# A change to a kernel

A Trainium2 kernel in raw Bass. Each change is traced through the code before it is run; then its result is given, and at the end why.

## The inputs

From the reference program:

~~~python
D_MODEL = 1024
BATCH = 1
SEQ = 256
DEPTH = 2
DEC_BATCH = 8
DEC_SEQ = 1
PAST_LEN = 2048
PAGE_SIZE = 128
N_BRANCH = 4
BRANCH_W = D_MODEL // N_BRANCH
RWKV_N = 64
RWKV_H = BRANCH_W // RWKV_N
RWKV_W_LORA = 32
RWKV_A_LORA = 32
RWKV_G_LORA = 64
RWKV_COLS = 3 * BRANCH_W + RWKV_W_LORA + RWKV_A_LORA + RWKV_G_LORA
RWKV_GN_EPS = 64e-5
ML_DH = 64
ML_H = BRANCH_W // ML_DH
ML_CONV = 4
GLA_H = 4
GLA_DV = BRANCH_W // GLA_H
GLA_DK = GLA_DV // 2
GLA_LORA = 16
GLA_TAU = 16.0
RG_BLOCKS = 4
RG_BW = BRANCH_W // RG_BLOCKS
RG_CONV = 4
RG_C = 8.0
CHUNK = 64
D_FF = 2816
N_EXPERTS = 8
TOP_K = 2
N_DENSE = (DEPTH + 1) // 2
N_MOE = DEPTH // 2
DN_ALPHA = (2 * DEPTH) ** 0.25
DN_BETA = (8 * DEPTH) ** -0.25
LN_EPS = 1e-5
IN_SIZES = (
    RWKV_COLS,
    2 * BRANCH_W,
    BRANCH_W,
    BRANCH_W,
    ML_H,
    ML_H,
    GLA_H * GLA_DK,
    GLA_H * GLA_DK,
    BRANCH_W,
    BRANCH_W,
    GLA_LORA,
    BRANCH_W,
    BRANCH_W,
    N_BRANCH * D_MODEL,
)
~~~

The reference program's inputs, by name, type and shape:

~~~text
x_prompt: float32 [1, 256, 1024]
x_sample: float32 [8, 1, 1024]
state_rwkv_shift: float32 [2, 8, 896]
state_rwkv_S: float32 [2, 8, 4, 64, 64]
state_mlstm_conv: float32 [2, 8, 3, 512]
state_mlstm_C: float32 [2, 8, 4, 64, 64]
state_mlstm_n: float32 [2, 8, 4, 64]
state_mlstm_m: float32 [2, 8, 4]
state_gla_S: float32 [2, 8, 4, 32, 64]
state_rglru_conv: float32 [2, 8, 3, 256]
state_rglru_h: float32 [2, 8, 256]
w_in: float32 [2, 1024, 7320]
b_in: float32 [2, 7320]
rwkv_mu: float32 [2, 896]
rwkv_w0: float32 [2, 256]
rwkv_w_up: float32 [2, 32, 256]
rwkv_a0: float32 [2, 256]
rwkv_a_up: float32 [2, 32, 256]
rwkv_g_up: float32 [2, 64, 256]
rwkv_k_k: float32 [2, 256]
rwkv_k_a: float32 [2, 256]
rwkv_r_k: float32 [2, 4, 64]
rwkv_ln_w: float32 [2, 256]
rwkv_ln_b: float32 [2, 256]
mlstm_conv_w: float32 [2, 4, 512]
mlstm_conv_b: float32 [2, 512]
mlstm_norm_w: float32 [2, 256]
gla_alpha_up: float32 [2, 16, 128]
gla_alpha_b: float32 [2, 128]
gla_norm_w: float32 [2, 256]
rglru_conv_w: float32 [2, 4, 256]
rglru_conv_b: float32 [2, 256]
rglru_wa: float32 [2, 4, 64, 64]
rglru_ba: float32 [2, 256]
rglru_wx: float32 [2, 4, 64, 64]
rglru_bx: float32 [2, 256]
rglru_lambda: float32 [2, 256]
w_branch: float32 [2, 4, 256, 1024]
w_out: float32 [2, 1024, 1024]
ln1_g: float32 [2, 1024]
ln1_b: float32 [2, 1024]
ffn_wg: float32 [1, 1024, 2816]
ffn_wu: float32 [1, 1024, 2816]
ffn_wd: float32 [1, 2816, 1024]
moe_router: float32 [1, 1024, 8]
moe_router_b: float32 [1, 8]
moe_wg: float32 [1, 8, 1024, 2816]
moe_wu: float32 [1, 8, 1024, 2816]
moe_wd: float32 [1, 8, 2816, 1024]
ln2_g: float32 [2, 1024]
ln2_b: float32 [2, 1024]
~~~

## The kernel

This version passes the check below. Parts that the changes do not touch are left out, as marked.

~~~python
from contextlib import ExitStack
import numpy as np
import concourse.bass as bass
from concourse import mybir
F32 = mybir.dt.float32
F32R = mybir.dt.float32r
I32 = mybir.dt.int32
U32 = mybir.dt.uint32
ALU = mybir.AluOpType
ACT = mybir.ActivationFunctionType
AX_X = mybir.AxisListType.X
P = 128
D = 1024
KT = D // P
DEPTH = 2
TP, TD = 256, 8
T = TP + TD
FF = 2816
NE = 8
CH = 64
NC = TP // CH
ALPHA = (2 * DEPTH) ** 0.25
# ... lines 23 to 61 left out
PE_FILL = {"loads9": 24, "rg.conv": 114, "rg1": 450, "ml.gcol": 14, "ml.kw3": 7, "ml.abs": 1, "ml.h": 52,
    "ml.cout": 54, "gl.turned": 4, "gl.attn": 17, "gl.state": 32, "gl.y": 44, "rw.wa": 13, "rw.ops": 91,
    "rw.turned": 118, "rw.bk0": 11, "rw.l0": 29, "rw.p20": 11, "rw.p40": 5, "rw.p80": 5, "rw.q20": 17, "rw.et0": 8,
# ... lines 65 to 105 left out
    d, u, c, part = item
# ... lines 107 to 123 left out
def _const_cols():
    at = 0
    for name, n in (("ident", P), ("mean", 1), ("mean4", 1), ("ones", TP), ("tri", P), ("iota", P), ("eps", 1),
# ... lines 127 to 133 left out
def constants():
# ... lines 135 to 140 left out
    put("ident", np.eye(P))
# ... lines 142 to 160 left out
class Steps:
    def __init__(self, nc, ctx, engine, table):
        self.engine = engine
        self.first, self.count, self.sem, self.fired, self.seen = {}, {}, {}, {}, {}
        for name, n in table:
            g = self.group(name, n)
            if g not in self.sem:
                self.sem[g] = ctx.enter_context(nc.semaphore(f"{g}_{engine}"))
# ... lines 169 to 174 left out
    def step(self, name, i=0):
# ... lines 176 to 181 left out
        return self.sem[g], 1
    def at(self, name, l, i=0):
# ... lines 184 to 186 left out
        return self.sem[g], l * self.count[g] + first + i + 1
# ... lines 188 to 210 left out
DVE_TABLE = (
# ... lines 212 to 216 left out
    ("gl.turned", 1), ("gl.attn", 1), ("gl.state", 1), ("gt.dv", 1), ("gl.y", 1),
    ("rw.mixed", 1), ("gt.kv", 1), ("gt.dec", 1), ("gt.dq", 1), ("gt.dy", 1), ("n2.centred", 1),
    ("n2.var", 1), ("gt.branch", 1), ("rw.sg", 1), ("rw.rk", 1), ("rw.ksum", 1),
    ("rw.bonus", 1), ("rw.cum", 1), ("rw.ops", 1), ("rd.dx", 1), ("rd.sa", 1), ("rd.vk", 1), ("rd.dec", 1), ("rd.dr", 1),
    ("rd.dy", 1), ("rd.dout", 1), ("rw.turned", 1), ("rw.bk", 2), ("rw.l", 2),
    ("rw.q0", 2), ("rw.q1", 2), ("rw.q2", 2), ("rw.v0", 2), ("rw.e", 6),
    ("rw.z", 4), ("rw.state", 4), ("rw.y", 2), ("n0.centred", 1), ("n0.var", 1),
    ("rw.branch", 1), ("ms.sum", 4), ("mg.out", 8), ("ln.sum", 2), ("ln.shifted", 2), ("ln.centred", 2),
    ("ln.squares", 2), ("ln.var", 2), ("ln.scaled", 8), ("ln.x", 2), ("ff.hid", 11), ("ff.hl", 11), ("ff.down", 8),
)
def col(ap, n):
    return ap.unsqueeze(2).broadcast_to([ap.shape[0], ap.shape[1], n])
def mid(ap, n):
    return ap.unsqueeze(1).broadcast_to([ap.shape[0], n, ap.shape[1]])
def program(nc, A, O):
    with ExitStack() as ctx:
        where, end = {}, [SBUF_FIRST]
        def sb(name, shape, dt=F32, at=None):
            where[name] = end[0] if at is None else at
            end[0] = where[name] + -(-4 * int(np.prod(shape[1:])) // 32) * 32
            assert end[0] <= SBUF_END, (name, end[0])
            return nc.alloc_sbuf_tensor_at(name, shape, dt, offset=where[name])
        def sem(name):
            return ctx.enter_context(nc.semaphore(name))
        pe_of = Steps(nc, ctx, "pe", PE_TABLE)
        act_of = Steps(nc, ctx, "act", ACT_TABLE)
        dve_of = Steps(nc, ctx, "dve", DVE_TABLE)
        if RECORD:
            for st in (pe_of, act_of, dve_of):
                st.scratch = sem(f"rec_{st.engine}")
        act_link, dve_link, tail_link = sem("act_link"), sem("dve_link"), sem("tail_link")
        hi_done, lo_done, x_hi, x_lo = sem("hi_done"), sem("lo_done"), sem("x_hi"), sem("x_lo")
        const_in, router_in, x_in = sem("const_in"), sem("router_in"), sem("x_in")
        par_in, layer_in = sem("par_in"), sem("layer_in")
# ... lines 251 to 256 stand in the diff
        placed, place_ready, placeT_pe, placeT_ready = sem("placed"), sem("place_ready"), sem("placeT_pe"), sem("placeT_ready")
        rows_gathered, rows_kept = sem("rows_gathered"), sem("rows_kept")
        gathered, gather_kept, gather_split = sem("gathered"), sem("gather_kept"), sem("gather_split")
        weights_used, weights_hi, weights_lo = sem("weights_used"), sem("weights_hi"), sem("weights_lo")
        tanh_done, gated, hidden = sem("tanh_done"), sem("gated"), sem("hidden")
        hidden_turned, turned_hi, turned_lo = sem("hidden_turned"), sem("turned_hi"), sem("turned_lo")
        last_centred = sem("last_centred")
        down_low = sem("down_low")
        down_kept, scattered, scatter_added = sem("down_kept"), sem("scattered"), sem("scatter_added")
        XH, XL = sb("XH", [P, KT, T], F32R), sb("XL", [P, KT, T], F32R)
        slots = sb("slots", [P, SLOTS, SLOT])
        con = sb("con", [P, NCON])
        par = sb("par", [P, NPAR])
        half = sb("half", [P, NPAR])
        lora = sb("lora", [P, 256])
        alup = sb("alup", [P, P])
        rgw = sb("rgw", [P, 4, P])
        X = sb("X", [P, KT, T])
        V8 = sb("V8", [P, KT, T])
        small = sb("small", [P, 612])
        count_i = sb("count_i", [1, 4], I32)
        SQ8 = sb("SQ8", [P, KT, T])
        BIG = sb("BIG", [P, (NU + GR + KT) * T])
        SCR = sb("SCR", [P, 12416])
        slots_rounded = sb("slots_rounded", [P, SLOTS, SLOT], F32R, at=where["slots"])
        mg_rounded = sb("mg_rounded", [P, SLOT], F32R, at=where["BIG"] + 4 * (NU + GR) * T)
        gt_rounded = sb("gt_rounded", [P, SLOT], F32R, at=where["BIG"] + 4 * NU * T)
        HH, HL = sb("HH", [P, FT, T], F32R, at=where["BIG"]), sb("HL", [P, FT, T], F32R)
        FWH = sb("FWH", [P, 4, SLOT], F32R)
        assert end[0] <= where["SCR"] + 4 * 12416
        WH = sb("WH", [P, AHEAD, SLOT], F32R, at=where["BIG"])
        XEH, XEL = sb("XEH", [P, 2, KT, P], F32R), sb("XEL", [P, 2, KT, P], F32R)
        more_ring = sb("more_ring", [P, XSLOTS - MSLOTS, SLOT])
# ... lines 290 to 299 left out
        assert end[0] <= where["X"]
# ... lines 301 to 311 left out
        mA = ctx.enter_context(nc.psum_tensor("mA", [P, 4, 512], F32))
        mW = ctx.enter_context(nc.psum_tensor("mW", [P, 4, 512], F32))
        WF = mW[:, :, :].rearrange("p a b -> p (a b)")
        def C(name, n=P, rows=P):
            return con[0:rows, CC[name]:CC[name] + n]
        mean_of, mean_of_half = (C(name, 1).broadcast_to([P, P]) for name in ("mean", "mean4"))
# ... lines 318 to 348 left out
        router = sm(KT, NE)
        rbias = sm(NE)
        sq8 = SQ8[:, :, :].rearrange("p a b -> p (a b)")
# ... lines 352 to 387 left out
        DL = ar(7, T)
        LW, AA, GG, TH = DL[:, 0:2, :], DL[:, 2:4, :], DL[:, 4:6, :], DL[:, 6, :]
        KKN, K4, RKV, NRM = ar(2, T), ar(2, T), ar(2, T), ar(2, T)
        AR = ar(2, 2, 2, P)
        BT, KTL, B2, K2 = ar(2, TP), ar(2, TP), ar(2, TP), ar(2, TP)
        DW, DKA, DKN, DK4 = ar(2, TD), ar(2, TD), ar(2, TD), ar(2, TD)
        ATK, BTK, KTK, VTK = ar(2, 256), ar(2, 256), ar(2, 256), ar(2, 256)
        NB, MKS = ar(4, 256), ar(4, 256)
        VW = BIG[:, TRX * T:TRX * T + 512].rearrange("p (a b) -> p a b", a=2)
        WT = ar(2, P)
        ZZ = BIG[:, TGV * T:TGV * T + 512].rearrange("p (a b) -> p a b", a=2)
        SS = ar(2, NC + 1, 64)
        assert ar.at <= 12416, ar.at
        ar = Area(SCR, 7 * T)
        DS, DX = ar(2, TD, 64), ar(2, TD, 64)
        DY = Area(SCR)(2, TD, 64)
        dead = BIG[:, TMQ * T:TMO * T]
        ND, NO, P2, P2T = (dead[:, 512 * i:512 * i + 512].rearrange("p (a b) -> p a b", a=4) for i in range(4))
        P4, P4T, QT, ET = (sq8[:, 512 * i:512 * i + 512].rearrange("p (a b) -> p a b", a=4) for i in range(4))
        EXPS = dead[:, 0:3 * 512].rearrange("p (a b t) -> p a b t", a=3, t=TP)
        OO = V8[:, 0:6, :]
        OT = SQ8[:, 0:6, :]
        MOG, GGS = U[:, TMO:TMO + 2, :], U[:, TGG:TGG + 2, :]
        RGY = U[:, TRY:TRY + 2, :]
        GTH = U[:, TRX:TRX + 2, :]
        YW = sq8[:, 0:512].rearrange("p (a b) -> p a b", a=2)
        BRANCH = {RG: RGY, ML: MOG, GL: GGS, RW: U[:, TR:TR + 2, :]}
        HF, FTH = (V8[:, i:i + 4, :].rearrange("p (a b) t -> p a b t", a=2) for i in (0, 4))
        ar = Area(places)
        LOG, TOP = ar(3, NE), ar(3, 8)
        TIX = ar(24).bitcast(U32).rearrange("p (a b) -> p a b", a=3)
        IXF = ar(3, 8)
        TW = ar(3, 2)
# ... lines 421 to 426 stand in the diff
        ar.at += 2 * T
        PG = ar(3, P)
        ar = Area(V8[:, :, :].rearrange("p a b -> p (a b)"), 1024)
        HT, ETH = ar(2, 256), ar(2, 256)
        weights, last_user, landings, splits = [], {}, [0] * SLOTS, [0]
        class Weight:
            def __init__(self, source, slot, user, place=None):
                self.source, self.slot, self.user = source, slot, user
                self.freed = last_user.get(slot)
                last_user[slot] = user
                landings[slot] += 1
                self.landed = slot_in[slot], 16 * landings[slot]
                self.raw, self.low = slots[:, slot, :], slots_rounded[:, slot, :]
                if place is not None:
                    self.rounded, key = place
                    self.place_freed = last_user.get(key)
                    last_user[key] = user
                    self.split = splits[0]
                    splits[0] += 1
                weights.append(self)
            def hi(self, half):
                return hi_done, 2 * self.split + half + 1
            def lo(self, half):
                return lo_done, 2 * self.split + half + 1
        def hi_place(l, s):
            p = HI_PLACE[s]
            if p == "mg":
                return mg_rounded[:, :], ("mg", l)
            if p == "gt":
                return gt_rounded[:, :], ("gt", l)
            return slots_rounded[:, HI_SLOTS[l][p], :], HI_SLOTS[l][p]
        def ffn_used(i):
            p, w = divmod(i - 2 * FC, 3)
# ... lines 460 to 493 left out
        def shift_bank(l, i):
            return mA[:, numbers["out", 0, 4] % 4, 0:T] if l == i == 0 else mW[:, 0, 0:T]
        block = ctx.enter_context(nc.Block())
        STORES, DECODED = 7, 5
        def last_pair(eng):
            eng.wait_ge(rounds_known, 1)
            return eng.value_load(count_i[0:1, 0:1], min_val=NE // 2 - 1, max_val=3 * (NE // 2) - 1)
        @block.sync
        def _(sp):
            sp.dma_start(X[:, :, :], A["x"]).then_inc(x_in, 16)
# ... lines 504 to 525 left out
            with sp.Fori(0, tail) as m:
                rows = [((m + ahead) & (NE // 2 - 1)) * PAIR for ahead in range(2)]
                for j in range(XSLOTS, PAIR + XSLOTS):
                    load_expert(m, rows[ORDER[j][0]], j, ORDER[j])
            with sp.Fori(tail, tail + 1) as m:
                for j in range(XSLOTS, PAIR):
                    load_expert(m, (NE // 2 - 1) * PAIR, j, LAST_ORDER[j])
            for p in range(4):
                sp.wait_ge(*x_ready(1, 1, p))
                sp.dma_start(O["y"][:, 2 * p:2 * p + 2, :], X[:, 2 * p:2 * p + 2, :]).then_inc(state_out, 16)
# ... lines 536 to 538 left out
        def _(pool):
            for l in range(DEPTH):
# ... lines 541 to 544 left out
                for dst, src in ((lora[:, :], "lora"), (alup[:, :], "alup"), (rgw[:, :, :], "rgw"), (shift_in, "shift"),
                                 (mbuf, "mconv"), (rbuf, "rconv"), (h0, "h0"), (n0, "n0"), (m0, "m0")):
                    pool.dma_start(dst, A[src][l]).then_inc(layer_in, 16)
                if l == 0:
                    pool.dma_start(router, A["router"]).then_inc(router_in, 16)
                    pool.dma_start(rbias, A["rbias"]).then_inc(router_in, 16)
# ... lines 551 to 590 left out
        def pair_of(kind, l, i=0):
            b = numbers[kind, l, i] % 4
            assert b % 2 == 0
            return mA[:, b:b + 2, :]
        def acc(kind, l, i):
            return mA[:, numbers[kind, l, i] % 4, 0:T]
        def ff_acc(c, i):
            return (mW, mA)[c % 2][:, i, 0:T]
# ... lines 599 to 606 left out
        TURNED = WF[:, 0:1024], WF[:, 1024:2048], mA[:, 2:4, :].rearrange("p a b -> p (a b)")
        LAST_BANKS = mW[:, 2:4, 0:T], mA[:, 0:2, 0:T], mA[:, 2:4, 0:T], mW[:, 2:4, 0:T]
        def moe_scalar(act, nact):
# ... lines 610 to 634 left out
            nact.activation(YEH[:, :], X[:, 0:4, :].rearrange("p a b -> p (a b)")[:, 0:D], ACT.Copy).then_inc(down_kept, 1)
            def keep_turned(m, u, c, last=False):
# ... lines 637 to 642 left out
                nact.activation(HEH[:, b, :], mA[:, 2 + b, 0:256], ACT.Copy).then_inc(turned_hi, 1)
            def bend(m, u, c, up):
# ... lines 645 to 647 left out
                nact.activation(ETH[:, b, :], mA[:, b, 0:256], ACT.Tanh, scale=0.5).then_inc(tanh_done, 1)
# ... lines 649 to 691 left out
        def _(act):
            nact = nc.scalar
            linked = [0]
            def link(ins):
                linked[0] += 1
                ins.then_inc(act_link, 1)
                act.wait_ge(act_link, linked[0])
# ... lines 699 to 702 left out
            def round_x(half):
                tiles = slice(4 * half, 4 * half + 4)
                nact.activation(XH[:, tiles, :], X[:, tiles, :], ACT.Copy).then_inc(x_hi, 1)
# ... lines 706 to 708 left out
            for l in range(DEPTH):
# ... lines 710 to 890 left out
                def norm(i):
                    nact.activation(lam4[:, 0:1], C("eps", 1), ACT.Sqrt)
                    for n, tiles in enumerate(LAST_SQUARES if l and i else SQUARES):
# ... lines 894 to 899 left out
                        nact.activation(V8[:, tiles, :], SQ8[:, tiles, :], ACT.Square).then_inc(*act_of.step("ln.sq", 4 * i + n))
                    if l and i:
                        act.wait_ge(*pe_of.at("ln.var", l, i))
                        nact.activation(V8[:, 3, :], mW[:, 1, 0:T], ACT.Sqrt, bias=C("eps", 1)).then_inc(*act_of.step("ln.sqrt", i))
                    else:
# ... lines 905 to 907 left out
                        nact.activation(V8[:, 3, :], V8[:, 3, :], ACT.Sqrt, bias=C("eps", 1)).then_inc(*act_of.step("ln.sqrt", i))
                    for p in range(4 if l == i == 0 else 3):
                        act.wait_ge(*dve_of.at("ln.scaled", l, 4 * i + p))
                        for j in (2 * p, 2 * p + 1):
                            ins = nact.activation((XH if l == i == 0 else X)[:, j, :], SQ8[:, j, :], ACT.Identity,
# ... lines 913 to 924 left out
                    act.wait_ge(*w.landed)
                    if w.place_freed:
                        act.wait_ge(*w.place_freed)
                    nact.activation(w.rounded, w.raw, ACT.Copy).then_inc(hi_done, 2)
                if l == 0:
                    act.wait_ge(*dve_of.at("rw.branch", l))
                    act.wait_ge(decoded_out, 16 * DECODED)
                    for i in range(3):
                        round_ffn(i)
                if l == DEPTH - 1:
                    act.wait_ge(*dve_of.at("ms.sum", l, 3))
                    for j in range(AHEAD):
                        act.wait_ge(*landed(0, j))
                        nact.activation(WH[:, HI_SLOT[j], :], expert_slot(j), ACT.Copy).then_inc(weights_hi, 1)
                norm(0)
                if l == 0:
                    for c in range(FC):
                        round_ffn(2 * c + 3)
                        act.wait_ge(*pe_of.at("ff.part", l, 2 * c))
                        if c >= 2:
                            act.wait_ge(*dve_of.at("ff.hid", l, c - 2))
                        for q in range(2):
                            ins = nact.activation(FTH[:, c % 2, q, :], ff_acc(c, q), ACT.Tanh, scale=0.5)
                        ins.then_inc(*act_of.step("ff.tanh", c))
                        round_ffn(2 * c + 4)
                    for i in range(2 * FC + 3, 2 * FC + 12):
                        round_ffn(i)
                else:
                    moe_scalar(act, nact)
                norm(1)
        def split_weights(dve, v, m, j):
            dve.wait_ge(weights_hi, m * PAIR + (j + 1))
            v.tensor_tensor(expert_low(j), expert_slot(j), WH[:, HI_SLOT[j % PAIR], :].bitcast(F32), ALU.subtract)\
# ... lines 958 to 974 stand in the diff
                ins = v.tensor_tensor(TW[0:n, i, 0:1], TOP[0:n, i, 1:2], TOP[0:n, i, 0:1], SUB)
                ins.then_inc(top_known, 1)
            dve.wait_ge(top_known, 3)
            for i in range(3):
                n = P if i < 2 else TD
                i8 = C("iota", NE, n)
                v.tensor_scalar(MASK[0:n, i, :], i8, IXF[0:n, i, 0:1], None, EQ)
                ins = v.tensor_scalar(TMPE[0:n, i, :], i8, IXF[0:n, i, 1:2], None, EQ)
            link(ins)
            for i in range(3):
                n = P if i < 2 else TD
                v.tensor_tensor(MASK[0:n, i, :], MASK[0:n, i, :], TMPE[0:n, i, :], ADD).then_inc(masked, 1)
            for i in range(2):
                split_rows(i)
            dve.wait_ge(ranked, 1)
            for i in range(3):
                n = P if i < 2 else TD
                ins = v.scalar_tensor_tensor(RANK[0:n, i, 0:NE], mA[0:n, 1, NE * i:NE * i + NE], 1.0, MASK[0:n, i, :], ADD, MUL)
            link(ins)
            for i in range(3):
                n = P if i < 2 else TD
                ins = v.tensor_scalar(RANK[0:n, i, 0:NE], RANK[0:n, i, 0:NE], -1.0, None, ADD)
            link(ins)
            for k in (1, 2):
                ins = v.tensor_scalar(RANK[:, :, NE * k:NE * k + NE], RANK[:, :, 0:NE], -float(P * k), None, ADD)
            link(ins)
            def place_tokens(n):
                dve.wait_ge(rows_gathered, 2 * n)
                for i in range(3):
                    ins = v.tensor_scalar(PL[:, i, :], C("iota"), RANK[:, i, bass.ds(n, 1)], None, EQ)
                ins.then_inc(placed, 1)
            def place_gates(n):
                dve.wait_ge(placed, n + 1)
# ... lines 1008 to 1010 left out
            def turned(n, u, bank=mW[:, 2, 0:T]):
                dve.wait_ge(placeT_pe, n + 1)
                v.tensor_reduce(GSLOT[:, u:u + 1], bank, AX_X, MAX)
                v.tensor_scalar(PLT[:, u, :], bank, 0.0, None, ALU.is_gt).then_inc(placeT_ready, 1)
            def add(n, i, bank=mW[:, 2:4, 0:T]):
                dve.wait_ge(scattered, n * KT + (i + 2))
                v.tensor_tensor(SQ8[:, i:i + 2, :], SQ8[:, i:i + 2, :], bank, ADD).then_inc(scatter_added, 1)
            def keep_low(n, u):
                dve.wait_ge(down_kept, n + 1)
                v.scalar_tensor_tensor(YEL[:, :], WF[:, 0:1024], GSLOT[:, u:u + 1], YEH[:, :].bitcast(F32), MUL, SUB)\
                    .then_inc(down_low, 1)
            def split_tokens(n, u, part):
                dve.wait_ge(gather_kept, 2 * n + (part + 1))
                v.tensor_tensor(XEL[:, u, 4 * part:4 * part + 4, :], mW[:, 3 - part, :].rearrange("p (k n) -> p k n", k=4),
                                XEH[:, u, 4 * part:4 * part + 4, :].bitcast(F32), SUB).then_inc(gather_split, 1)
            place_tokens(0)
            split_rows(2)
            link(v.tensor_reduce(CNT[0:1, 0:1], mA[0:1, 1, 3 * NE:4 * NE], AX_X, MAX))
            v.tensor_scalar(CNT[0:1, 1:2], CNT[0:1, 0:1], float(P), 1.0, ALU.is_gt, ADD)
            link(v.tensor_scalar(CNT[0:1, 2:3], CNT[0:1, 0:1], float(2 * P), None, ALU.is_gt))
            link(v.tensor_tensor(CNT[0:1, 1:2], CNT[0:1, 1:2], CNT[0:1, 2:3], ADD))
            link(v.tensor_scalar(CNT[0:1, 3:4], CNT[0:1, 1:2], float(NE // 2), -1.0, MUL, ADD))
            v.tensor_copy(count_i[0:1, 0:1], CNT[0:1, 3:4]).then_inc(rounds_known, 1)
            dve.wait_ge(top_exp, 1)
            for i in range(3):
                n = P if i < 2 else TD
                link(v.tensor_scalar(TW[0:n, i, 1:2], TW[0:n, i, 0:1], 1.0, None, ADD))
                link(v.reciprocal(TW[0:n, i, 1:2], TW[0:n, i, 1:2]))
                link(v.tensor_tensor(TW[0:n, i, 0:1], TW[0:n, i, 0:1], TW[0:n, i, 1:2], MUL))
                i8 = C("iota", NE, n)
                v.tensor_scalar(GATE[0:n, i, 0:NE], i8, IXF[0:n, i, 0:1], TW[0:n, i, 1:2], EQ, MUL)
                link(v.tensor_scalar(LOG[0:n, i, :], i8, IXF[0:n, i, 1:2], TW[0:n, i, 0:1], EQ, MUL))
                ins = v.tensor_tensor(GATE[0:n, i, 0:NE], GATE[0:n, i, 0:NE], LOG[0:n, i, :], ADD)
            link(ins)
# ... lines 1045 to 1053 stand in the diff
            def split_turned(m, u, c):
                b = (FC * u + c) % 2
                dve.wait_ge(turned_hi, (2 * m + u) * FC + (c + 1))
                v.tensor_tensor(HEL[:, b, :], mA[:, 2 + b, 0:256], HEH[:, b, :].bitcast(F32), SUB).then_inc(turned_lo, 1)
            def gate(m, u, c):
                b, g = (FC * u + c) % 2, (2 * m + u) * FC + (c + 1)
                dve.wait_ge(tanh_done, g)
                v.scalar_tensor_tensor(ETH[:, b, :], ETH[:, b, :], 1.0, mA[:, b, 0:256], ADD, MUL).then_inc(gated, 1)
                dve.wait_ge(gated, g)
                dve.wait_ge(hidden_turned, g)
                v.tensor_tensor(HT[:, b, :], ETH[:, b, :], mA[:, b, 256:512], MUL).then_inc(hidden, 1)
            for c in range(2):
                split_weights(dve, v, 0, FIRST + 2 * c)
                gate(0, 0, c)
                if c:
                    split_turned(0, 0, 0)
                split_weights(dve, v, 0, FIRST + 2 * c + 1)
            tail = last_pair(dve)
            def experts(m, last):
                for u in range(2):
                    n = 2 * m + u
                    more = not (last and u)
                    for c, items in chunk_steps(u, last):
                        x = next_chunk(u, c) + (1,)
                        up = pos(x, last) if x in items else -1
                        ahead = [j for j in (pos(item, last) + AHEAD for item in items) if more or j < PAIR]
                        if 3 <= c < 7:
                            add(n, 2 * (c - 3))
                        if c == 7 and more:
                            place_tokens(n + 1)
                            place_gates(n + 1)
                        if c == 9 and more:
                            turned(n + 1, 1 - u)
# ... lines 1087 to 1107 left out
            for i in range(0, KT, 2):
                add(tail * 2 + 2, i, LAST_BANKS[i // 2])
                if i == 2:
                    dve.wait_ge(scatter_added, tail * 8 + 11)
                    v.tensor_tensor(V8[:, 0:2, :], SQ8[:, 0:2, :], SQ8[:, 2:4, :], ADD).then_inc(*dve_of.step("ln.sum", 1))
            dve.wait_ge(scatter_added, tail * 8 + 13)
        @block.vector
        def _(dve):
            v = nc.vector
            linked = [0, 0]
            def link(ins):
                linked[0] += 1
                links[0] += 1
                own = linked[0]
                ins.then_inc(dve_link, 1)
                between[0](f"link{links[0]}")
                dve.wait_ge(dve_link, own)
# ... lines 1125 to 1148 left out
            def unit():
                return C("i64", 64).unsqueeze(1).unsqueeze(1).broadcast_to([P, 2, TD, 64])
# ... lines 1151 to 1311 left out
            def split_x(n, h):
                tiles = slice(4 * h, 4 * h + 4)
                dve.wait_ge(x_hi, 3 * n + h + 1)
                v.tensor_tensor(XL[:, tiles, :], X[:, tiles, :], XH[:, tiles, :].bitcast(F32), SUB).then_inc(x_lo, 1)
            for l in range(DEPTH):
# ... lines 1317 to 1385 left out
                v.tensor_tensor_scan(row(0), C("ones", TP, 4), f[:, 0:TP], 0.0, MUL, ADD)
# ... lines 1387 to 1433 left out
                link(v.tensor_tensor_scan(GB, C("reset", TP), la[:, 0:TP], 0.0, MUL, ADD))
# ... lines 1435 to 1453 left out
                done(v.tensor_copy(GKT, mW[:, 1, 0:256].rearrange("p (a b) -> p a b", a=2)), "gl.turned")
# ... lines 1455 to 1464 left out
                for e in range(2):
                    ins = v.tensor_tensor(GKV[:, e::2, :], mW[:, e, :].rearrange("p (c n) -> p c n", c=2), mid(C("gm", 256), 2), MUL)
# ... lines 1467 to 1515 left out
                for j in range(2):
                    ins = v.tensor_tensor_scan(RKV[:, j, 0:TP], C("reset", TP), LW[:, j, 0:TP], 0.0, MUL, ADD)
# ... lines 1518 to 1544 left out
                done(v.memset(SS[:, :, 0, :], 0.0), "rw.turned")
                for g in range(2):
# ... lines 1547 to 1550 left out
                    v.tensor_tensor(NB, WF[:, 0:1024].rearrange("p (h t) -> p h t", h=4), mid(C("mb", 256), 4), MUL)
                    done(v.tensor_tensor(MKS, WF[:, 1024:2048].rearrange("p (h t) -> p h t", h=4), mid(C("mk", 256), 4), MUL),
# ... lines 1553 to 1555 left out
                    for e in range(2):
                        m2 = mW[:, e, 0:256].rearrange("p (h t) -> p h t", h=2)
                        v.tensor_tensor(ND[:, 2 * e:2 * e + 2, :], m2, mid(C("ml16"), 2), MUL)
                        v.tensor_tensor(NO[:, 2 * e:2 * e + 2, :], m2, mid(C("mlo"), 2), MUL)
                    v.tensor_tensor(QT, NB[:, :, 0:P], mid(C("ident"), 4), ADD)
# ... lines 1561 to 1605 left out
                def finish(n, i, kind, name):
                    halves = [slice(0, 4), slice(4, 8)]
                    if i == 4:
                        dve.wait_ge(*pe_of.at("ln.mean", l, n))
                        v.tensor_tensor(SQ8[:, halves[0], :], SQ8[:, halves[0], :], mid(mW[:, 0, 0:T], 4), SUB)\
                            .then_inc(*dve_of.step("ln.centred", n))
                        done(v.scalar_tensor_tensor(SQ8[:, halves[1], :], X[:, halves[1], :], 2 * ALPHA, mid(mW[:, 0, 0:T], 4),
                                                    MUL, SUB), "ln.shifted", n)
                    dve.wait_ge(*pe_of.at(name, l, i))
                    if i < 4:
                        done(v.scalar_tensor_tensor(SQ8[:, i, :], X[:, i, :], 2 * ALPHA, acc(kind, l, i), MUL, ADD), name, i)
                    else:
                        done(v.tensor_tensor(SQ8[:, i, :], SQ8[:, i, :], acc(kind, l, i), ADD), name, i)
                    if i in (1, 2):
                        link(v.tensor_tensor(V8[:, 0, :], V8[:, 0, :] if i == 2 else SQ8[:, 0, :], SQ8[:, i, :], ADD))
                    if i == 3:
                        v.tensor_tensor(V8[:, 0, :], V8[:, 0, :], SQ8[:, i, :], ADD).then_inc(*dve_of.step("ln.sum", n))
# ... lines 1623 to 1626 left out
                    if i == 5:
                        link(v.tensor_tensor(V8[:, 1, :], SQ8[:, 4, :], SQ8[:, 5, :], ADD))
# ... lines 1629 to 1631 left out
                    if i == 6:
                        v.tensor_tensor(V8[:, 1, :], V8[:, 1, :], SQ8[:, 6, :], ADD)
# ... lines 1634 to 1649 left out
                def norm(i):
                    pairs = [slice(2 * p, 2 * p + 2) for p in range(4)]
                    def centre(p):
                        return v.tensor_tensor(SQ8[:, pairs[p], :], SQ8[:, pairs[p], :], mid(shift_bank(l, i), 2), SUB)
                    def scale(p):
                        v.tensor_tensor(SQ8[:, pairs[p], :], SQ8[:, pairs[p], :], mid(V8[:, 3, :], 2), MUL)\
                            .then_inc(*dve_of.step("ln.scaled", 4 * i + p))
                    def shape(p):
                        for j in (2 * p, 2 * p + 1):
                            ins = v.tensor_scalar(X[:, j, :], SQ8[:, j, :], pc(f"ln{i + 1}g", j), pc(f"ln{i + 1}b", j), MUL, ADD)
# ... lines 1660 to 1676 left out
                    if l == i == 0:
                        dve.wait_ge(*dve_of.at("ln.scaled", l, 1))
                        for p in range(4):
# ... lines 1680 to 1683 left out
                            v.tensor_tensor(XL[:, pairs[p], :], X[:, pairs[p], :], XH[:, pairs[p], :].bitcast(F32), SUB)\
# ... lines 1685 to 1695 left out
                    dve.wait_ge(*act_of.at("ln.x", l, 3 * i + 2))
                norm(0)
                if l == 0:
                    for c in range(FC):
                        split_ffn(2 * c + 2)
                        dve.wait_ge(*act_of.at("ff.tanh", l, c))
                        for q in range(2):
                            ins = v.scalar_tensor_tensor(FTH[:, c % 2, q, :], FTH[:, c % 2, q, :], 1.0,
                                                         ff_acc(c, q), ADD, MUL)
                        link(ins)
                        dve.wait_ge(*pe_of.at("ff.part", l, 2 * c + 1))
                        for q in range(2):
                            ins = v.tensor_tensor(HF[:, c % 2, q, :], FTH[:, c % 2, q, :], ff_acc(c, 2 + q), MUL)
                        done(ins, "ff.hid", c)
                        tiles = slice(2 * c, 2 * c + 2)
                        link(v.tensor_copy(HH[:, tiles, :], HF[:, c % 2, :, :]))
                        v.tensor_tensor(HL[:, tiles, :], HF[:, c % 2, :, :], HH[:, tiles, :].bitcast(F32), SUB)\
                            .then_inc(*dve_of.step("ff.hl", c))
                        split_ffn(2 * c + 3)
                    split_ffn(2 * FC + 2)
                    for p in range(4):
                        if p < 3:
                            split_ffn(2 * FC + 3 * p + 3)
                        for i in range(2 * p, 2 * p + 2):
                            finish(1, i, "d", "ff.down")
                        if p < 3:
                            split_ffn(2 * FC + 3 * p + 4)
                            split_ffn(2 * FC + 3 * p + 5)
                else:
                    moe_vector(dve, v, link, linked)
                norm(1)
        def moe_tensor(pe, mm):
            pe.wait_ge(router_in, 32)
# ... lines 1729 to 1741 stand in the diff
                turn_rows_of_x(i)
            pe.wait_ge(masked, 3)
            ones = C("ones", P)
            for i in range(4):
                m = (P, P, TD, P)[i]
                for k in range(min(i + 1, 3)):
                    n = P if k < 2 else TD
                    w = C("tri", m, n) if k == i else con[0:n, CC["ones"]:CC["ones"] + m]
                    ins = mm(mA[0:m, 1, NE * i:NE * i + NE], w, MASK[0:n, k, :], k == 0, k == min(i, 2))
            ins.then_inc(ranked, 1)
            turn_rows_of_x(2)
            def turn_placement(n, bank=mW[:, 2, :]):
                pe.wait_ge(place_ready, n + 1)
                for i in range(3):
                    m = P if i < 2 else TD
                    ins = nc.tensor.transpose(bank[:, P * i:P * i + m], PG[0:m, i, :], C("ident", m, m))
                ins.then_inc(placeT_pe, 1)
            def gather_rows(n, part, first=False):
                if part and not first:
                    pe.wait_ge(placeT_ready, n + 1)
                for i in range(3):
                    m = P if i < 2 else TD
                    if first:
                        pe.wait_ge(rows_lo, i + 1)
                    for x in (XTH, XTL):
                        ins = mm(mW[:, 3 - part, :], PL[0:m, i, :], x[0:m, i, 512 * part:512 * part + 512],
                                 i == 0 and x is XTH, i == 2 and x is XTL)
                ins.then_inc(rows_gathered, 1)
            def turn_rows(n, part):
                pe.wait_ge(rows_kept, 2 * n + (part + 1))
                for k in range(4):
                    f = P * (4 * part + k)
                    ins = nc.tensor.transpose(mW[:, 3 - part, P * k:P * k + P], YE[:, f:f + P], C("ident"))
                ins.then_inc(gathered, 1)
            def scatter(n, i, placed):
                pe.wait_ge(scatter_added, n * 4 + (i // 2 + 1))
                for q in range(2):
                    mm(mW[:, 2 + q, 0:T], YEH[:, P * (i + q):P * (i + q) + P], placed, True, False)
                    mm(mW[:, 2 + q, 0:T], YEL[:, P * (i + q):P * (i + q) + P], placed, False, True).then_inc(scattered, 1)
# ... lines 1781 to 1789 stand in the diff
                b = (FC * u + c) % 2
                for q in range(2):
                    ins = nc.tensor.transpose(mA[:, 2 + b, P * q:P * q + P], HT[:, b, P * q:P * q + P], C("ident"))
                ins.then_inc(hidden_turned, 1)
            def down(m, u, c, last):
                n, j, b2 = 2 * m + u, pos((0, u, c, 2), last), (FC * u + c) % 2
                if c == 0:
                    pe.wait_ge(down_low, n + 1)
                pe.wait_ge(turned_lo, n * FC + (c + 1))
                pe.wait_ge(weights_lo, m * PAIR + (j + 1))
                wh, wl = WH[:, HI_SLOT[j % PAIR], :], expert_low(j)
                for q in range(2):
                    for h, w in ((HEH, wh), (HEH, wl), (HEL, wh)):
                        for b in range(2):
                            ins = mm(mW[:, b, :], h[:, b2, P * q:P * q + P], w[:, D * q + 512 * b:D * q + 512 * b + 512],
                                     c == q == 0 and h is HEH and w is wh, c == FC - 1 and q == 1 and h is HEL)
                ins.then_inc(weights_used, 1)
            def gate_up(m, u, c, part, j):
                n, t, out = 2 * m + u + c // FC, (u + c // FC) % 2, mA[:, (FC * u + c) % 2, :]
                if c % FC == 0:
                    pe.wait_ge(gather_split, 2 * n + (part + 1))
                pe.wait_ge(weights_lo, m * PAIR + (j + 1))
                wh, wl = WH[:, HI_SLOT[j % PAIR], :], expert_low(j)
                for k in range(4):
                    for x, w in ((XEH, wh), (XEH, wl), (XEL, wh)):
                        ins = mm(out, x[:, t, 4 * part + k, :], w[:, 512 * k:512 * k + 512],
# ... lines 1816 to 1821 stand in the diff
            tail = last_pair(pe)
            def experts(m, last):
                for u in range(2):
                    n = 2 * m + u
                    more = not (last and u)
                    for c, items in chunk_steps(u, last):
                        if 3 <= c < 7:
                            pe.wait_ge(down_low, n + 1)
                            scatter(n, 2 * (c - 3), PLT[:, 1 - u, :])
                        for item in items:
                            part = item[3]
                            if part == 2:
                                if item[2] == c - 2:
                                    turn_hidden(m, u, c - 1) if c < FC + 1 or more else None
                                    if c == 10 and more:
                                        turn_rows(n + 1, 1)
                                down(m, u, item[2], last)
                            else:
                                gate_up(m, u, c, part, pos(item, last))
                        if c == 2:
                            turn_hidden(m, u, 1)
                        if c == 8 and more:
                            pe.wait_ge(scatter_added, n * 4 + 5)
                            turn_placement(n + 1)
                            gather_rows(n + 1, 0)
                        if c == 9 and more:
                            gather_rows(n + 1, 1)
                            turn_rows(n + 1, 0)
            with pe.Fori(0, tail) as m:
                experts(m, False)
            with pe.Fori(tail, tail + 1) as m:
                experts(m, True)
            pe.wait_ge(down_low, tail * 2 + 3)
# ... lines 1855 to 1864 left out
            for k in range(4, KT):
                if k % 2 == 0:
                    pe.wait_ge(scatter_added, tail * 8 + (12 if k == 4 else 13))
                ins = mm(mW[:, 0, 0:T], mean_of, SQ8[:, k, :], False, k == KT - 1)
            ins.then_inc(*pe_of.step("ln.mean", 1))
        @block.tensor
        def _(pe):
            def mm(out, w, x, start=True, stop=True):
                return nc.tensor.matmul(out, w, x, start=start, stop=stop, skip_group_check=True)
            def turn(out, x, n=P):
                return nc.tensor.transpose(out, x, C("ident", n, n))
# ... lines 1876 to 1904 left out
            def keep_clock(n):
                for _ in range(n):
                    mm(mW[:, 3, 0:T], C("ident"), con[:, 0:T])
            bo = C("bo")
            pe.wait_ge(x_in, 16)
            for l in range(DEPTH):
                xs = [X[:, k, :] for k in range(KT)]
# ... lines 1912 to 1916 left out
                def tail_of(name):
                    def into(k):
                        free(numbers[name, l, k])
                        return mA[:, numbers[name, l, k] % 4, :]
# ... lines 1921 to 1935 left out
                    if name in ("ml.mean", "ml.var", "gl.var"):
# ... lines 1937 to 1942 left out
                        for k in range(2):
                            ins = mm(into(k)[:, 0:T], C("bom"), (OO if name == "ml.mean" else OT)[:, first + k, :])
# ... lines 1945 to 2006 left out
                def head_norm(name, tiles):
                    for k, i in enumerate(tiles):
                        ins = mm(mW[:, k, 0:T], C("bom"), OO[:, i, :])
# ... lines 2010 to 2012 left out
                    for k, i in enumerate(tiles):
                        ins = mm(mW[:, 2 + k, 0:T], C("bom"), OT[:, i, :])
# ... lines 2015 to 2023 left out
                for j in range(4):
                    ins = mm(mW[:, j, 0:T], rgw[:, j, :], RC[:, j % 2, :])
# ... lines 2026 to 2043 left out
                def spread(bank, at, width, x):
                    for h in range(4):
                        j, p0 = h // 2, 64 * (h % 2)
                        one = con[0:4, CC["ident"] + h:CC["ident"] + h + 1].broadcast_to([4, 64])
# ... lines 2048 to 2054 left out
                for h in range(4):
# ... lines 2056 to 2059 left out
                    one = con[0:4, CC["ident"] + h:CC["ident"] + h + 1].broadcast_to([4, P])
                    mm(mW[:, b, 0:256], one, MR[0:4, 3 * T:3 * T + TP], True, False)
                    mm(mW[:, b, 0:128], C("ident"), C("neg"), False, True)
                    mm(mW[:, b, 256:384], one, MR[0:4, 3 * T + P:3 * T + TP], True, False)
                    mm(mW[:, b, 256:384], C("ident"), C("neg"), False, True).then_inc(*pe_of.step("ml.logd", h))
# ... lines 2065 to 2072 left out
                for h in range(4):
                    j, p0 = h // 2, 64 * (h % 2)
                    for b, lhs in ((j, None), (2 + j, C("ones", 64))):
# ... lines 2076 to 2085 left out
                for h in range(4):
# ... lines 2087 to 2090 left out
                    for c in range(2):
                        ins = mm(mW[p0:p0 + 64, 0, P * j + 64:P * j + 65], MKT[:, c, 64 * h:64 * h + 64], C("ones", 1),
# ... lines 2093 to 2104 left out
                fill("gl.turned")
                pe.wait_ge(*dve_of.at("gl.turned", l))
# ... lines 2107 to 2162 left out
                fill("rw.turned")
                pe.wait_ge(*dve_of.at("rw.turned", l))
# ... lines 2165 to 2265 left out
                def norm(i):
# ... lines 2267 to 2278 left out
                    mm(shift_bank(l, i), mean_of, SQ8[:, 7, :], False, True).then_inc(*pe_of.step("ln.delta", i))
# ... lines 2280 to 2362 left out
def lay_out(i):
    f = {k: np.asarray(x) for k, x in i.items()}
    L = DEPTH
# ... lines 2366 to 2382 left out
    moe = np.empty((NE, FC, 3, P, SLOT), np.float32)
    gu = np.stack([f[w][0].reshape(NE, 2, 4, P, FC, 256) for w in ("moe_wg", "moe_wu")], 5)
    moe[:, :, 0:2] = gu.transpose(0, 4, 1, 3, 2, 5, 6).reshape(NE, FC, 2, P, SLOT)
    moe[:, :, 2] = f["moe_wd"][0].reshape(NE, FC, 2, P, D).transpose(0, 1, 3, 2, 4).reshape(NE, FC, P, SLOT)
    moe = moe.reshape(NE * FC * 3, P, SLOT)
    out["moe"] = np.concatenate([moe, moe[0:2]])
    out["router"] = np.ascontiguousarray(f["moe_router"][0].reshape(KT, P, NE).transpose(1, 0, 2))
    out["rbias"] = np.ascontiguousarray(np.broadcast_to(f["moe_router_b"], (P, NE)))
# ... lines 2391 to 2405 left out
    rgw = np.zeros((L, P, 4, P), np.float32)
    for k, name in enumerate(("rglru_wa", "rglru_wx")):
        for j in range(2):
            for e in range(2):
                rgw[:, 64 * e:64 * e + 64, 2 * k + j, 64 * e:64 * e + 64] = f[name][:, 2 * j + e]
    out["rgw"] = rgw
# ... lines 2412 to 2454 left out
~~~

## The check

Each version is built for the chip and then run in the instruction-level simulator with its race detector on. The run must end, and the outputs must be finite and agree with the reference within bounds. A version can fail by a data race, a semaphore race, a deadlock, NaN or inf, wrong values, a read of memory that it has not written, or a refusal by the build. The simulator fills memory that was never written with NaN and refuses most reads of bytes that still belong to an earlier tile.

## Change 1, to the kernel above

~~~diff
--- before.py
+++ after.py
@@ -251,6 +251,7 @@
         ml_state_in, gl_state_in, rw_state_in = sem("ml_state_in"), sem("gl_state_in"), sem("rw_state_in")
         state_out, decoded_out = sem("state_out"), sem("decoded_out")
         slot_in = [sem(f"slot_in{i}") for i in range(XSLOTS)]
+        logits_kept, logits_turned = sem("logits_kept"), sem("logits_turned")
         logits_done, rows_turned, rows_hi, rows_lo = sem("logits_done"), sem("rows_turned"), sem("rows_hi"), sem("rows_lo")
         top_known, top_exp, masked, ranked = sem("top_known"), sem("top_exp"), sem("masked"), sem("ranked")
         rounds_known, rows_begun = sem("rounds_known"), sem("rows_begun")
@@ -421,6 +422,7 @@
         MASK, TMPE = ar(3, NE), ar(3, NE)
         GATE, RANK = ar(3, 3 * NE + 1), ar(3, 3 * NE + 1)
         CNT = ar(8)
+        LT = rgw[:, :, :].rearrange("p a b -> p (a b)")[:, 0:T]
         GSLOT = ar(2)
         ar = Area(con, SCRATCH)
         YE = ar(D)
@@ -958,17 +960,18 @@
                 .then_inc(weights_lo, 1)
         def moe_vector(dve, v, link, linked):
             MUL, ADD, SUB, MAX, EQ = ALU.mult, ALU.add, ALU.subtract, ALU.max, ALU.is_equal
-            link(v.tensor_scalar(SQ8[:, :, :], X[:, :, :], 2 * ALPHA, None, MUL))
             def split_rows(i):
                 n = P if i < 2 else TD
                 dve.wait_ge(rows_hi, i + 1)
                 v.tensor_tensor(XTL[0:n, i, :], TURNED[i][0:n, :],
                                 XTH[0:n, i, :].bitcast(F32), SUB).then_inc(rows_lo, 1)
             dve.wait_ge(logits_done, 1)
+            v.tensor_copy(LT[0:NE, :], mA[0:NE, 0, 0:T]).then_inc(logits_kept, 1)
             dve.wait_ge(router_in, 32)
+            dve.wait_ge(logits_turned, 1)
             for i in range(3):
                 n = P if i < 2 else TD
-                link(v.tensor_tensor(LOG[0:n, i, :], mA[0:n, (0, 2, 3)[i], 0:NE], rbias[0:n, :], ADD))
+                link(v.tensor_tensor(LOG[0:n, i, :], mA[0:n, 2, NE * i:NE * i + NE], rbias[0:n, :], ADD))
                 link(v.max(TOP[0:n, i, :], LOG[0:n, i, :]))
                 link(v.max_index(TIX[0:n, i, :], TOP[0:n, i, :], LOG[0:n, i, :]))
                 v.tensor_copy(IXF[0:n, i, :], TIX[0:n, i, :])
@@ -1045,9 +1048,10 @@
             for k in (1, 2):
                 v.tensor_copy(GATE[:, :, NE * k:NE * k + NE], GATE[:, :, 0:NE])
             place_gates(0)
-            turned(0, 0, mA[:, 1, 0:T])
             for part in range(2):
                 split_tokens(0, 0, part)
+            turned(0, 0, mA[:, 1, 0:T])
+            v.tensor_scalar(SQ8[:, :, :], X[:, :, :], 2 * ALPHA, None, MUL)
             keep_low(0, 1)
             dve.sem_inc(scatter_added, 1)
             dve.sem_inc(hidden, 2)
@@ -1729,13 +1733,19 @@
             for k in range(KT):
                 if k % 2 == 0:
                     pe.wait_ge(*x_ready(1, 0, k // 2))
+                ins = mm(mA[0:NE, 0, 0:T], router[:, k, :], X[:, k, :], k == 0, k == KT - 1)
+            ins.then_inc(logits_done, 1)
+            def turn_logits():
+                pe.wait_ge(logits_kept, 1)
                 for i in range(3):
                     n = P if i < 2 else TD
-                    ins = mm(mA[0:n, (0, 2, 3)[i], 0:NE], X[:, k, P * i:P * i + n], router[:, k, :], k == 0, k == KT - 1)
-            ins.then_inc(logits_done, 1)
+                    ins = nc.tensor.transpose(mA[0:n, 2, NE * i:NE * i + NE], LT[0:NE, P * i:P * i + n], C("ident", NE, NE))
+                ins.then_inc(logits_turned, 1)
             def turn_rows_of_x(i):
                 n = P if i < 2 else TD
                 for k in range(KT):
+                    if i == 0 and k == 4:
+                        turn_logits()
                     ins = nc.tensor.transpose(TURNED[i][0:n, P * k:P * k + P], X[:, k, P * i:P * i + n], C("ident"))
                 ins.then_inc(rows_turned, 1)
             for i in range(2):
@@ -1781,9 +1791,9 @@
             pe.wait_ge(placed, 1)
             for part in range(2):
                 gather_rows(0, part, True)
-            turn_rows(0, 0)
+            for part in range(2):
+                turn_rows(0, part)
             turn_placement(0, mA[:, 1, :])
-            turn_rows(0, 1)
             pe.sem_inc(hidden_turned, 2)
             def turn_hidden(m, u, c):
                 pe.wait_ge(hidden, (2 * m + u) * FC + (c + 3))
@@ -1816,6 +1826,8 @@
                                  part == k == 0 and x is XEH and w is wh, part == 1 and k == 3 and x is XEL)
                 ins.then_inc(weights_used, 1)
             for c in range(2):
+                if c:
+                    pe.wait_ge(placeT_ready, 1)
                 for part in range(2):
                     gate_up(0, 0, c, part, 2 * c + part)
             turn_hidden(0, 0, 0)
~~~

### Trace

1. Hunks in order.
 - Two semaphores are added, `logits_kept` and `logits_turned`.
 - `LT` is a view of `rgw`, first `T`=264 of 512 columns.
 - `moe_vector` loses the linked write of `SQ8`, gains a copy of `mA` bank 0 into `LT`, a wait on `logits_turned`, and reads logits from `mA` bank 2 at columns 0:8, 8:16 and 16:24.
 - `turned(0, 0, ...)` moves behind both `split_tokens`, followed by the `SQ8` write without a link.
 - The router matmul is swapped to `[NE, T]` in `mA` bank 0. `turn_logits` transposes it into bank 2, called inside `turn_rows_of_x(0)` at k=4.
 - Both `turn_rows(0, part)` now precede `turn_placement(0, mA[:, 1, :])`.
 - `gate_up` for c=1 gets a wait `placeT_ready` >= 1.

2. Router matmul shapes. `mm(mA[0:NE, 0, 0:T], router[:, k, :], X[:, k, :], ...)`: stationary [128,8], moving [128,264], output [8,264], 1056 bytes, within one 2 KiB bank. k=0 starts and k=7 stops, so all eight tiles sum in one group. `router_in` >= 32 is waited on at the head of `moe_tensor`, and `x_ready` at k=0,2,4,6 as before. Element (e,t) is sum over d of router[d,e]·X[d,t], the old logit transposed.

3. Transposes. i=0: input `LT[0:8, 0:128]`, output [128,8] at columns 0:8, identity `con[0:8, ident:ident+8]`. i=1: columns 128:256 to 8:16. i=2: n=8, input `LT[0:8, 256:264]`, output `mA[0:8, 2, 16:24]`. The reader uses `mA[0:n, 2, NE * i:NE * i + NE]`, the same columns and partitions. The outputs are disjoint and none accumulates on another, so bits cleared in the bank do no harm. The dtype is fp32 throughout, legal in PSUM. Index and shape agree.

4. Can the logits handshake lock? PE: eight matmuls increment `logits_done`, then k=0..3 of row transposes into `mW` bank 0, then the wait on `logits_kept`. DVE: waits `logits_done` >= 1, copies, increments `logits_kept`, waits `router_in` and `logits_turned` >= 1. PE needs nothing from DVE other than the copy, and the copy needs only the matmuls. After the third transpose, k=4..7 proceed. `turn_logits` is called only when `i == 0 and k == 4`, so each semaphore rises once. No cycle.

5. Are banks shared by two engines at once? DVE copies bank 0 of `mA` while PE writes `TURNED[0]`, which is `mW` banks 0 and 1. DVE reads bank 2 after `logits_turned`, carried by the last transpose; the Trainium skill (TensorE: Matmul & The Clock Gate) says matmuls complete in program order, so the first two are covered. PE then writes `mW` only until `masked` >= 3. That increment comes after all three `LOG` reads. `TURNED[2]`, banks 2 and 3 of `mA`, is written after that wait. Ranking writes bank 1 after it too. Bank 0 is next written by `gate_up(0,0,0,...)`, far behind the copy. The old code already wrote banks 0 and 2 at this point after `x_ready`, and the new writes come no earlier.

6. Is `rgw` free for `LT`? The visible user is the PE matmul `rgw[:, j, :]` in the rg branch of each layer; the layer 1 use is upstream of the branch output, the norm and `logits_done`, on which DVE waits. The pool load for l=1 had to land before that use. Lines 290 to 299, where more tensors are placed with an end asserted below `where["X"]`, are left out, so an overlay on `rgw` cannot be excluded. `LT` lives only until the transposes at k=4; the first `rows_turned` increment comes after them on PE, so anything ACT writes on that signal is later. The printed lines show no write inside the window.

7. The `SQ8` write: is it ordered before the first read? The first read is `add(0, 0)` at c=3. Between them DVE runs `keep_low`, `split_weights` and `gate`, where `dve.wait_ge(gated, g)` waits on an increment by a later DVE instruction. ScalarE and VectorE queues are strict FIFO in the skill's PSUM page, and a finished later instruction follows the large write; an intervening DVE instruction also removes the stale read by the Vector page. `dve.sem_inc(scatter_added, 1)` may rise before the write ends, but it only admits PE into `mW` banks 2 and 3, not `SQ8`. PE reads of `SQ8` for the mean come after the loop, behind many `scatter_added` increments.

8. Is the value of `SQ8` the same? It needs `X` unchanged until then. The late `turn_rows_of_x(2)` and the ACT copy `YEH <- X[:, 0:4, :]` read X with no visible write to X before `norm(1)`. ACT's readers of old `SQ8` ended at `ln.x`, waited on at the end of `norm(0)`. The old contents are not read between.

9. The removed `link` drops one increment and its own wait together; `own = linked[0]` is counted, so later thresholds follow. It also shifts the label in `between[0](f"link{links[0]}")`. What that hook does is in omitted lines; it stays a small open point.

10. Placement reordering. PE: `gather_rows(0,0)`, `(0,1)`, `turn_rows(0,0)` waits `rows_kept` >= 1, `turn_rows(0,1)` waits >= 2, then `turn_placement` waits `place_ready` >= 1. DVE: `place_gates(0)` gives the last, before `split_tokens`, which waits `gather_kept` 1 and 2. These come from ACT after `gathered`. Then `turned` waits `placeT_pe` >= 1, with PE not held by DVE in between. Banks: part 0 in `mW` 3, part 1 in `mW` 2, placement in `mA` 1. The count reduction over `mA[0:1, 1, 24:32]` precedes `place_gates` on DVE, so bank 1 is free. ACT's order in lines 610 to 634 is unseen; keeping rows and tokens in either interleaving meets these waits.

11. Bank 1 of `mA` against `gate_up`. Formerly `gather_split` implied `turned` had read. Now it does not. c=0 writes bank 0, so it may overlap `turned` on bank 1. c=1 writes bank 1 and first meets `pe.wait_ge(placeT_ready, 1)`, carried by `turned`'s second and last bank read. That closes the collision. DVE reaches `turned` before any wait on gate results, so c=1 cannot lock.

12. `GSLOT[:, 0]` and `PLT[:, 0]` are now written later. Their users at n=0 kept output and n=1 scatter follow `down`, which follows PE's c=1 wait, so the writes are upstream. `keep_low(0, 1)` uses slot 1, untouched.

13. Weighing: no fault emerges from the printed lines. The riskiest new access is PE's write of `mA` bank 1 in `gate_up` at c=1, closed by `pe.wait_ge(placeT_ready, 1)`; next is `LT` over `rgw`, closed by `logits_done` and `logits_kept`. What remains open is the hook label and the unseen overlay. The forecast is a pass.

Verdict before the run: it passes the check (chance of passing: 86 in 100).

### Result

The version passed the check.

## Why change 1 passed

A near version failed with a data race:

~~~text
PsumBankConflict: PSUM bank conflict (core 0): PE WRITE(mA) and the earlier DVE READ(mA) both use PSUM bank 1, partitions 0-31, and nothing orders them: the earlier instruction is DVE instruction #1059 and engine PE is only synchronized with DVE instructions through #1057.
Prior Instruction I-5714 : DVE TensorScalarPtr out=[dt.float32r@PLT_83_set:[[528, 128], [1, 264]]] in=[dt.float32@mA_set+512:[[2048, 128], [1, 264]], 0] op0=AluOpType.is_gt reverse0=False op1=AluOpType.bypass reverse1=False apply_transpose=False is_tensor_scalar_addr=False is_scalar_tensor_tensor=False is_tensor_tensor_scan=False negate_second_output=False  update:S[placeT_ready]++1
[cut]
~~~

From that version to this one:

~~~diff
--- before.py
+++ after.py
@@ -1827,4 +1827,6 @@
                 ins.then_inc(weights_used, 1)
             for c in range(2):
+                if c:
+                    pe.wait_ge(placeT_ready, 1)
                 for part in range(2):
                     gate_up(0, 0, c, part, 2 * c + part)
~~~

The riskiest place is bank 1 of `mA`. The change moves `turned(0, 0, mA[:, 1, 0:T])` behind both `split_tokens(0, 0, part)`. Before, `turned` came first on DVE, so PE's wait on `gather_split` inside `gate_up` also covered its two reads of bank 1. Now `gather_split` can reach 2 with those reads still ahead. For c=0 `gate_up` writes `mA[:, 0, :]`, another bank. For c=1 it writes `mA[:, 1, :]`, where `c % FC == 0` is false, so it meets no `gather_split` wait at all, and its waits on `weights_lo` (>= 3 and >= 4) do not cover `turned`: the lines that trace those splits are left out, but the message below has PE synchronized with DVE only through #1057.

`if c: pe.wait_ge(placeT_ready, 1)` closes this, because `placeT_ready` is raised by the `is_gt` instruction, the last DVE read of the bank before `gate_up` writes it.

The near version lacks exactly these two lines. Its message names that instruction, `PLT` written from `mA_set+512` with `update:S[placeT_ready]++1`, as DVE #1059, while PE is synchronized only through #1057. The PE write is cut from the message; `gate_up(0, 0, 1, 0, 2)` is the likely one. The decisive rule, one bank and quadrant never used by two engines unordered, comes from the message and the Trainium skill's page "PSUM — Partial Sum Buffer".

The trace in hindsight. The forecast was right. Step 11 decided it: it saw that `gather_split` no longer covers `turned`, that c=0 uses bank 0, and that c=1 first meets `pe.wait_ge(placeT_ready, 1)`, carried by the second bank read. The near run confirms this. Steps 6, 9 and 10 left doubts on omitted lines: an overlay on `rgw`, the `between[0]` hook, and ACT's order. The pass settles them for the simulator, not for the chip.

To carry over. When a PSUM read is moved behind the instruction whose semaphore the bank's next writer waits on, check that the writer now waits, directly or through another engine's wait, on a semaphore raised by the last read itself, by a later compute instruction of the reading engine, or by or behind an explicit drain of that engine.
